# A change to a kernel

A Trainium2 kernel in Tile. Each change is traced through the code before it is run; then its result is given, and at the end why.

## The inputs

From the reference program:

~~~python
D_MODEL = 1024
BATCH = 1
SEQ = 256
DEPTH = 2
GRID_W = 64
CTX_LEN = 256
N_HEADS_NA = 8
HEAD_DIM_NA = 64
D_NA = N_HEADS_NA * HEAD_DIM_NA
WIN_R = 8
WIN_C = 16
Q_BLK_C = 16
HALO_C = Q_BLK_C + WIN_C
N_HEADS_SSD = 8
HEAD_DIM_SSD = 64
D_SSD = N_HEADS_SSD * HEAD_DIM_SSD
N_GROUPS_SSD = 2
D_STATE = 128
D_CONV = 5
CHUNK = 128
DT_MIN = 1e-3
DT_MAX = 1e-1
ROPE_BASE = 10000.0
D_MIX = D_NA + D_SSD
GN = N_GROUPS_SSD * D_STATE
CONV_CH = D_SSD + 2 * GN
OFF_K = D_NA
OFF_V = 2 * D_NA
OFF_Z = 3 * D_NA
OFF_XBC = OFF_Z + D_SSD
OFF_DT = OFF_XBC + CONV_CH
D_IN_PROJ = OFF_DT + 2 * N_HEADS_SSD
D_FF = 2816
N_EXPERTS = 8
TOP_K = 2
D_FF_EXPERT = 3584
N_DENSE = (DEPTH + 1) // 2
N_MOE = DEPTH // 2
DEEPNORM_ALPHA = (2.0 * DEPTH) ** 0.25
DEEPNORM_BETA = (8.0 * DEPTH) ** -0.25
LN_EPS = 1e-5
RMS_EPS = 1e-5
kernel_name = 'hybrid_natten_ssd_moe_deepnorm_dit'
_drawn_inputs = setup_inputs
def setup_inputs(seed: int = 0) -> dict:
    key = jax.random.key(seed)
    ks = jax.random.split(key, 24)
    f32 = jnp.float32
    nrm = lambda k, shape, s: jax.random.normal(k, shape, f32) * s
    dt0 = jnp.exp(jax.random.uniform(ks[11], (DEPTH, 2, N_HEADS_SSD), f32, math.log(DT_MIN), math.log(DT_MAX)))
    return {
        'x': nrm(ks[0], (BATCH, SEQ, D_MODEL), 1.0),
        'c': nrm(ks[1], (BATCH, D_MODEL), 1.0),
        'ctx': nrm(ks[2], (BATCH, CTX_LEN, D_MODEL), 1.0),
        'c_ctx': nrm(ks[3], (D_MODEL,), 1.0),
        'w_mod': nrm(ks[4], (DEPTH, D_MODEL, 6 * D_MODEL), 0.5 * D_MODEL ** -0.5),
        'b_mod': nrm(ks[5], (DEPTH, 6 * D_MODEL), 0.01),
        'w_in': nrm(ks[6], (DEPTH, D_MODEL, D_IN_PROJ), D_MODEL ** -0.5),
        'w_out': nrm(ks[7], (DEPTH, D_MIX, D_MODEL), DEEPNORM_BETA * D_MIX ** -0.5),
        'na_rpb': nrm(ks[8], (DEPTH, N_HEADS_NA, 2 * WIN_R - 1, 2 * WIN_C - 1), 0.1),
        'conv_w': nrm(ks[9], (DEPTH, D_CONV, CONV_CH), D_CONV ** -0.5),
        'conv_b': nrm(ks[10], (DEPTH, CONV_CH), 0.01),
        'dt_bias': dt0 + jnp.log(-jnp.expm1(-dt0)),
        'a_log': jnp.log(jax.random.uniform(ks[12], (DEPTH, 2, N_HEADS_SSD), f32, 1.0, 16.0)),
        'd_skip': 1.0 + nrm(ks[13], (DEPTH, N_HEADS_SSD), 0.01),
        'ssd_norm_w': 1.0 + nrm(ks[14], (DEPTH, D_SSD), 0.01),
        'ln_g': 1.0 + nrm(ks[15], (DEPTH, 2, D_MODEL), 0.01),
        'ln_b': nrm(ks[16], (DEPTH, 2, D_MODEL), 0.01),
        'ffn_w_gate': nrm(ks[17], (N_DENSE, D_MODEL, D_FF), D_MODEL ** -0.5),
        'ffn_w_up': nrm(ks[18], (N_DENSE, D_MODEL, D_FF), D_MODEL ** -0.5),
        'ffn_w_down': nrm(ks[19], (N_DENSE, D_FF, D_MODEL), DEEPNORM_BETA * D_FF ** -0.5),
        'router_w': nrm(ks[20], (N_MOE, D_MODEL, N_EXPERTS), D_MODEL ** -0.5),
        'moe_w_gate': nrm(ks[21], (N_MOE, N_EXPERTS, D_MODEL, D_FF_EXPERT), D_MODEL ** -0.5),
        'moe_w_up': nrm(ks[22], (N_MOE, N_EXPERTS, D_MODEL, D_FF_EXPERT), D_MODEL ** -0.5),
        'moe_w_down': nrm(ks[23], (N_MOE, N_EXPERTS, D_FF_EXPERT, D_MODEL), DEEPNORM_BETA * D_FF_EXPERT ** -0.5),
    }
def setup_inputs(seed=0):
    import zlib
    import numpy as np
    out = dict(_drawn_inputs(seed))
    spreads = {}
    factors = {'b_mod': 3.467, 'na_rpb': 8.0, 'conv_b': 7.844, 'd_skip': 8.0, 'ssd_norm_w': 7.823}
    for name, (base, spread) in spreads.items():
        noise = np.random.default_rng([zlib.crc32(name.encode()), seed]).standard_normal(out[name].shape)
        drawn = base * np.exp(spread * noise) if base else spread * noise
        out[name] = __import__('jax').numpy.asarray(drawn.astype(out[name].dtype))
    for name, factor in factors.items():
        out[name] = (out[name] * factor).astype(out[name].dtype)
    return out
~~~

## The kernel

This version passes the check below. Parts that the changes do not touch are left out, as marked.

~~~python
import itertools
import math
from contextlib import ExitStack
import numpy as np
import concourse.bass as bass
import concourse.tile as tile
from concourse import mybir
F32 = mybir.dt.float32
F32R = mybir.dt.float32r
I32 = mybir.dt.int32
AF = mybir.ActivationFunctionType
OP = mybir.AluOpType
# ... lines 13 to 15 left out
P = 128
D = 1024
NK = D // P
# ... lines 19 to 21 left out
HD = 64
WIN = 16
NEG = -1e30
ALPHA = (2.0 * DEPTH) ** 0.25
# ... lines 26 to 28 left out
NE = 8
# ... lines 30 to 33 left out
def constants():
    t = np.arange(P)
    le = (t[:, None] <= t[None, :]).astype(np.float32)
    lt = (t[:, None] < t[None, :]).astype(np.float32)
    cols = [np.eye(P, dtype=np.float32), le, lt, le.T, lt.T, np.ones((P, P), np.float32)]
# ... lines 39 to 42 left out
    cols.append(np.concatenate([mask, mask], axis=0))
# ... lines 44 to 55 left out
    cols.append(np.tile(np.arange(256, dtype=np.float32), (P, 1)))
    e = np.arange(NE)
    cols.append(np.tile((e[None, :] < e[:, None]).astype(np.float32).reshape(1, 64), (P, 1)))
    return np.ascontiguousarray(np.concatenate(cols, axis=1).astype(np.float32))
# ... lines 60 to 62 left out
class Build:
# ... lines 64 to 67 left out
        self.uid = 0
        self.filler = []
# ... lines 70 to 73 left out
    def pool(self, es, name, bufs, space=None, side=None):
        kw = dict(name=name, bufs=bufs, reuse_waits="tile")
        if space is not None:
            kw["space"] = space
            if space == DRAM:
                kw.pop("reuse_waits")
        if side is not None:
            kw["side"] = side
        return es.enter_context(self.tc.tile_pool(**kw))
    def bank(self, nm="acc"):
        self.uid += 1
        tag = self.tags.get(nm, "A")
        return self.ps.tile([P, 512], F32, tag=tag, bufs=self.banks[tag], name=f"{nm}{self.uid}")
    def tbank(self, nm="tr"):
        self.uid += 1
        tag = self.tags.get(nm, "T")
        return self.ps.tile([P, 512], F32, tag=tag, bufs=self.banks[tag], name=f"{nm}{self.uid}")
# ... lines 91 to 93 left out
        self.ps = self.pool(self.esps, "ps", 2, PSUM)
# ... lines 95 to 97 left out
    def split_unit(self, src, shape, nm="u"):
        nc = self.nc
        self.uid += 1
        hi = self.sp.tile(shape, F32R, tag="whi", name=f"{nm}h{self.uid}")
        lo = self.sp.tile(shape, F32R, tag="wlo", name=f"{nm}l{self.uid}")
# ... lines 103 to 105 left out
        eng.tensor_tensor(lo, src, hi, op=OP.subtract)
# ... lines 107 to 115 left out
    def drain(g):
        for _ in g:
            pass
# ... lines 119 to 121 left out
        live = [True] * len(parts)
# ... lines 123 to 129 left out
    def setup(self, es):
# ... lines 131 to 133 left out
        self.use_banks(dict(A=6, T=2), {})
        self.dram = self.pool(es, "dram", 1, DRAM)
        self.esraw = ExitStack()
        self.raw = self.pool(self.esraw, "raw", 3, side="right")
        self.modp = self.pool(es, "modp", 1)
        self.sp = self.pool(es, "sp", 4)
        self.small = self.pool(es, "small", 2)
# ... lines 141 to 145 left out
        self.ident = cA[:, C_ID:C_ID + P]
        self.le, self.lt = cA[:, C_LE:C_LE + P], cA[:, C_LT:C_LT + P]
        self.ge, self.gt = cA[:, C_GE:C_GE + P], cA[:, C_GT:C_GT + P]
        self.one = cA[:, C_ONE:C_ONE + P]
# ... lines 150 to 153 left out
        nc.scalar.activation(th, crow, AF.Tanh, scale=0.5)
        nc.vector.tensor_scalar(crow, crow, 0.5, None, op0=OP.mult)
        nc.vector.scalar_tensor_tensor(crow, th, 1.0, crow, op0=OP.add, op1=OP.mult)
        self.sT = cst.tile([P, NK, 32], F32, name="sT")
        nc.gpsimd.memset(self.sT, 0.0)
        tp = self.tbank()
        nc.tensor.transpose(tp[:, :16], crow, self.ident[:16, :16])
# ... lines 161 to 163 left out
        nc.gpsimd.dma_start(brows, a["b_mod"].rearrange("l (v p) -> (l v) p", p=P))
        tp = self.tbank()
        nc.tensor.transpose(tp[:, :96], brows, self.ident[:96, :96])
        bmod = cst.tile([P, 96], F32, name="bmod")
        nc.vector.tensor_copy(bmod, tp[:, :96])
        self.bmod = bmod.rearrange("p (l v j) -> p l v j", l=2, v=6)
# ... lines 170 to 176 stand in the diff
        nc, a, cst = self.nc, self.a, self.cst
        with ExitStack() as est:
            tmp = self.pool(est, "rtmp", 1, side="right")
            rows = tmp.tile([96, P], F32, name="rows")
            nc.gpsimd.dma_start(rows[0:32, :], a["ln_g"].rearrange("l i (j p) -> (l i j) p", p=P))
            nc.gpsimd.dma_start(rows[32:64, :], a["ln_b"].rearrange("l i (j p) -> (l i j) p", p=P))
# ... lines 183 to 186 left out
            tp = self.tbank()
            nc.tensor.transpose(tp[:, :88], rows[:88, :], self.ident[:88, :88])
            nc.tensor.transpose(tp[:, 128:208], crows, self.ident[:80, :80])
# ... lines 190 to 213 left out
    def mod_group(self, l, g, pool):
# ... lines 215 to 228 left out
        bm = pool.tile([P, 512], F32, tag="bm", name=f"bm{l}{g}")
        nc.vector.tensor_copy(bm, pm)
        tp = self.tbank()
        for cc in range(4):
            nc.tensor.transpose(tp[:, cc * P:(cc + 1) * P], bm[:, cc * P:(cc + 1) * P], self.ident)
        tv = tp.rearrange("p (cc i r) -> p cc i r", cc=4, r=32)
# ... lines 235 to 243 left out
    def col_rows(self, dst, cols, pool, plus=0.0, times=1.0):
        nc = self.nc
        self.uid += 1
        gc = pool.tile([P, 16], F32, tag="gc", name=f"gc{self.uid}")
        for i in range(2):
            nc.vector.tensor_scalar(gc[:, i * NK:(i + 1) * NK], cols[i], plus, times, op0=OP.add, op1=OP.mult)
        tp = self.tbank()
        nc.tensor.transpose(tp[:16, :P], gc, self.ident)
        gr = pool.tile([16, P], F32, tag="gr", name=f"gr{self.uid}")
        nc.vector.tensor_copy(gr, tp[:16, :P])
        nc.gpsimd.dma_start(dst.rearrange("s (j p) -> (s j) p", p=P), gr)
    def affine_cols(self, l, which, lnl=None, lni=None):
        nc = self.nc
        sh, sc = (0, 1) if which == 0 else (3, 4)
        m = self.modc[l]
        A = self.small.tile([P, 2, NK], F32, tag="affA", name=f"affA{l}{which}")
        Bc = self.small.tile([P, 2, NK], F32, tag="affB", name=f"affB{l}{which}")
# ... lines 261 to 269 left out
    def modulate(self, src, s, j, A, Bc, m, pooled=False):
        nc = self.nc
        self.uid += 1
        t = self.modp.tile([P, 256], F32, tag="mtmp", bufs=3, name=f"mt{self.uid}")
# ... lines 274 to 282 left out
    def to_mT(self, *args):
        self.drain(self.to_mT_steps(*args))
    def to_mT_steps(self, xh, s, A, Bc, m):
        nc = self.nc
        for j2 in range(4):
# ... lines 288 to 309 left out
        t = pool.tile([P, 6, GRID], F32, tag="bias", bufs=3, name=f"bias{l}{h}")
# ... lines 311 to 323 left out
        for i, ((ah, al), (bh, bl)) in enumerate(pairs):
# ... lines 325 to 330 left out
        ps = self.bank("fm")
# ... lines 332 to 335 left out
    def tm_block(self, raw, m, tts, inner=False):
# ... lines 337 to 350 left out
        ps = [self.bank("tm") for _ in tts]
# ... lines 352 to 356 left out
        for o, tt in zip(ps, tts):
# ... lines 358 to 365 left out
        tp = self.tbank()
        for tt in range(4):
# ... lines 368 to 370 left out
        tv = tp[:, :64].rearrange("p (t r h) -> p r t h", t=4, r=2)
# ... lines 372 to 375 left out
        nc.scalar.activation(e, e, AF.Exp, scale=-1.0)
# ... lines 377 to 389 left out
        tp = self.tbank()
# ... lines 391 to 398 left out
        tp = self.tbank()
# ... lines 400 to 421 left out
        tt0, nt = 2 * s0, 2 * ns
# ... lines 423 to 441 left out
            rt = pp.tile([P, 256], F32, tag="rt", bufs=1, name=f"rt{l}{ch}")
# ... lines 443 to 452 left out
    def mixer(self, l, m, esm, es_live, mix, fill, before_lat=None):
        nc, a, tc = self.nc, self.a, self.tc
        lat_only = l == 1
        tts = [2, 3] if lat_only else [0, 1, 2, 3]
        q0 = 256 if lat_only else 0
        w_in = a["w_in"][l]
        lp = self.pool(es_live, f"lv{l}", 1)
# ... lines 460 to 464 left out
        at = lp.tile([P, 2, 4, 8], F32, name=f"a{l}")
# ... lines 466 to 470 left out
        with ExitStack() as es:
# ... lines 472 to 474 left out
            if lat_only:
# ... lines 476 to 486 left out
                for f in self.filler:
                    self.drain(f)
# ... lines 489 to 540 left out
        self.use_banks(dict(A=6, T=2), {})
    def ssd(self, l, wk, lv, dtt, mix, tts):
# ... lines 543 to 546 left out
        def chunk_state(tt, r):
            xe = wk.tile([P, 8, HD], F32, tag="xe", name=f"xe{l}{tt}{r}")
# ... lines 549 to 557 left out
            t = wk.tile([P, 8, HD], F32, tag="st", bufs=6, name=nm)
# ... lines 559 to 561 left out
            t = wk.tile([P, 8, HD], F32, tag="st", bufs=6, name=nm)
# ... lines 563 to 581 left out
        for tt in tts:
# ... lines 583 to 616 left out
            for r in range(2):
                st = enter[(tt, r)]
# ... lines 619 to 640 left out
    def attention(self, l, wk, qT, kT, v, cmask, mix, tts, q0):
        nc = self.nc
        def scores(lat, tt, h, bias, sm):
# ... lines 644 to 646 left out
            sv = s[:, :nk * P]
# ... lines 648 to 665 left out
        def values(pair, h0, pTs):
# ... lines 667 to 672 left out
            for i, tt in enumerate(pair):
                self.uid += 1
                rs = wk.tile([P, 2, HD], F32, tag="rs", name=f"rs{self.uid}")
# ... lines 676 to 680 left out
            rb = wk.tile([P, 256], F32, tag="rb", name=f"rb{l}{pair[0]}{h0}")
# ... lines 682 to 688 left out
        sms, ps, pTs = {}, {}, {}
        for n in range(len(items) + 2):
            if n < len(items):
# ... lines 692 to 696 left out
                if i == 0 and lat:
                    bias = self.rpb_tile(l, h, wk, cmask)
                ps[n] = scores(lat, tt, h, bias if lat else None, sms[(tt,)])
            if 0 <= n - 1 < len(items):
                pair, h, i = items[n - 1]
                if i == 0:
                    pTs[h % 2] = self.sp.tile([P, 4, 256], F32, tag="whi", name=f"pT{l}{pair[0]}{h}")
                flip(pair[0] == 2, h, i, ps.pop(n - 1), pTs[h % 2])
                if h % 2 and i:
                    values(pair, h - 1, dict(pTs))
            if n % 2 == 1:
                yield
    @staticmethod
    def mix_o(l, mix, j):
        return mix[j][:, :512] if l == 0 else mix[2 + j // 2][:, (j % 2) * 256:(j % 2 + 1) * 256]
    def bcast(self, pool, src, tag, nm):
        t = pool.tile([P, D], F32, tag=tag, name=nm)
# ... lines 714 to 724 stand in the diff
        self.last_pow = nc.gpsimd.tensor_tensor(mv[:, 2:3], mv[:, 2:3], self.mhalf[:, 0:1], op=OP.pow)
        return mv[:, 0:1], mv[:, 2:3]
    def normalise(self, t, over=1.0, stats=None):
        nc = self.nc
        mean, rstd = stats or self.moments(t, over)
        self.uid += 1
        nb = self.small.tile([P, 1], F32, tag="nb", bufs=4, name=f"nb{self.uid}")
        nc.vector.scalar_tensor_tensor(nb, mean, -1.0, rstd, op0=OP.mult, op1=OP.mult)
        nc.scalar.activation(t, t, AF.Identity, scale=rstd, bias=nb)
    def mix_T(self, l, mix, tts, pool):
        nc = self.nc
        n = len(tts)
        mh = pool.tile([P, NK, n * P], F32R, name=f"mxh{l}")
        ml = pool.tile([P, NK, n * P], F32R, name=f"mxl{l}")
        for j in range(NK):
            if j < 4:
                o = self.mix_o(l, mix, j)
                nc.scalar.activation(mh[:, j, :], o, AF.Copy)
                nc.vector.tensor_tensor(ml[:, j, :], o, mh[:, j, :], op=OP.subtract)
            else:
                tp = self.tbank("mx")
                for i, tt in enumerate(tts):
                    nc.tensor.transpose(tp[:, i * P:(i + 1) * P], mix[tt][:, j * P:(j + 1) * P], self.ident)
                tv = tp[:, :n * P]
                w = self.normw[:, l, j - 4:j - 3]
                nc.scalar.activation(mh[:, j, :], tv, AF.Copy, scale=w)
# ... lines 751 to 757 stand in the diff
            hs = slice(half * 512, (half + 1) * 512)
            rw = self.load_cols(a["w_out"][l], half * 512, 512, "wo")
            for i, o in self.tm_block(rw, mx, range(n), inner=(half == 1)):
                tt = tts[i]
                t = ot(tt, f"ot{l}{tt}{half}")
# ... lines 763 to 769 stand in the diff
        if callable(pool):
            gb, bb = pool(a["ln_g"][l, i], a["ln_b"][l, i])
        else:
            gb = self.bcast(pool, a["ln_g"][l, i], "g0", f"lg{l}{i}")
            bb = self.bcast(pool, a["ln_b"][l, i], "g1", f"lb{l}{i}")
        for tt in tts:
            self.affine(xh[tt], dst[tt], gb, bb)
    def affine(self, x, dst, gb, bb):
        for half in range(2):
            hs = slice(half * 512, (half + 1) * 512)
            self.nc.gpsimd.tensor_tensor(dst[:, hs], x[:, hs], gb[:, hs], op=OP.mult)
            self.nc.gpsimd.tensor_tensor(dst[:, hs], dst[:, hs], bb[:, hs], op=OP.add)
    def ffn(self, m, pf, acc, after_ctx, at_lat, before_last, before_down):
# ... lines 783 to 796 left out
        def down(rd, nf, hts, tts, first, g=None):
# ... lines 798 to 830 left out
            hts = [tuple(pf.tile([P, 512], F32R, tag=f"h{x}", bufs=5, name=f"h{x}{f0}_{c}") for x in "hl")
                   for c in range(nf)]
# ... lines 833 to 855 left out
        for tt in tts:
# ... lines 857 to 866 left out
    def route_weights(self, A, Bc, rwt, pm):
# ... lines 868 to 870 left out
        rb = pm.tile([P, NK, NE], F32, name="rb")
        part = pm.tile([P, 2, NE], F32, name="rpart")
        rs = pm.tile([P, 2, NE], F32, name="rsum")
        pick = pm.tile([P, NE], F32, name="rpick")
# ... lines 875 to 878 left out
        tp = self.tbank()
# ... lines 880 to 883 left out
    def route(self, x, stats, rwt, pm):
        nc = self.nc
        rw, rs, pick, ci = rwt
        self.iota = ci[:, 0:256]
        tri = ci[:, 256:320].rearrange("p (a b) -> p a b", a=NE)
        T = lambda shape, nm, dt=F32: pm.tile(shape, dt, name=nm)
        with ExitStack() as e2:
            pr = self.pool(e2, "rt", 1)
            hT = pr.tile([P, NK, 256], F32, name="hT")
            for j4 in range(2):
                for i in range(2):
                    tp = self.bank("hr")
                    for jj in range(4):
                        j = j4 * 4 + jj
                        nc.tensor.transpose(tp[:, jj * P:(jj + 1) * P], x[i][:, j * P:(j + 1) * P], self.ident)
                    nc.scalar.activation(hT[:, j4 * 4:j4 * 4 + 4, i * P:(i + 1) * P],
                                         tp.rearrange("p (j t) -> p j t", j=4), AF.Copy)
            lp = self.tbank("lg")
            for k in range(NK):
                g = k % 4
                nc.tensor.matmul(lp[32 * g:32 * g + 32, :256], rw[:, k, :], hT[:, k, :], start=(k < 4), stop=(k >= 4))
            lgT = pr.tile([P, 256], F32, name="lgT")
            nc.scalar.activation(lgT, lp[:, :256], AF.Copy)
            lp = self.tbank("lg")
# ... lines 908 to 946 stand in the diff
            nc.vector.tensor_tensor(comb, comb, sel, op=OP.mult)
            nc.vector.tensor_reduce(sc[:, 1], comb, AX.X, OP.add)
            nc.vector.reciprocal(sc[:, 2], sc[:, 1])
            nc.vector.tensor_tensor(comb, comb, bc2(sc[:, 2]), op=OP.mult)
            self.tap("lg", lg)
            self.tap("comb", comb)
            self.tap("pos", pos)
        yield
    def route_turns(self, rt, pm):
        nc = self.nc
        sel, comb, pos, cnt = rt
        num = self.iota[:, 0:NE]
        T = lambda shape, nm, dt=F32: pm.tile(shape, dt, name=nm)
        key, rank, oh = T([P, NE], "key"), T([P, NE], "rank"), T([P, NE, NE], "oh")
        sq = [P, NE, NE]
        nc.vector.scalar_tensor_tensor(key, cnt, 8.0, num, op0=OP.mult, op1=OP.subtract)
# ... lines 963 to 967 left out
        sw, turn = T(sq, "sw"), T([P, NE], "turn", I32)
# ... lines 969 to 981 left out
        nc.vector.scalar_tensor_tensor(cap, cap, float(P), few, op0=OP.add, op1=OP.add)
        rest, mx = T([P, NE + 1], "rest", I32), T([P, 1], "kmx")
        nc.vector.tensor_tensor(few, cnt, cap, op=OP.subtract)
        nc.vector.tensor_reduce(mx, few, AX.X, OP.max)
        nc.vector.tensor_copy(rest[:, :NE], few)
        nc.vector.tensor_copy(rest[:, NE:], mx)
        later = T([P, 2, NE], "later")
        nc.vector.tensor_tensor(later, pos, cap[:, None, :].to_broadcast([P, 2, NE]), op=OP.subtract)
        return by_turn, turn, rest, (sel, comb, later)
    def moe_raw(self, src, nm):
        self.uid += 1
        n, f = src.shape[0] // P, src.shape[1]
        self.raw_turn.append(self.raw_turn.pop(0))
        pool = self.mraw[self.raw_turn[-1]]
        t = pool.tile([P, n, f], F32, tag="mraw", name=f"{nm}{self.uid}")
        self.nc.sync.dma_start(t, src.rearrange("(k p) f -> p k f", p=P))
        return t
# ... lines 999 to 1051 stand in the diff
            J["ws"].append(ws)
            yield
    def mm(self, o, xs, wh, wl, first, last):
        nc = self.nc
        n = len(xs)
        if isinstance(xs[0], tuple):
            self.mm3(o, [(x, (wh[i], wl[i])) for i, x in enumerate(xs)], first, last)
            return
        for i, x in enumerate(xs):
# ... lines 1061 to 1069 left out
    def jobs(self, M, todo, J0=None, side=None):
        nc, a, pj = self.nc, self.a, M["pj"]
        g2, acc = M["g2"], M["acc"]
# ... lines 1073 to 1077 left out
        def gate_up(J, c, which):
            src = a["moe_w_gate" if which == 0 else "moe_w_up"][0]
            os = [self.bank("gu") for _ in J["xe"]]
            for kq in range(2):
                rw = self.moe_raw(weights(src, J["e"], kq * 512, (kq + 1) * 512, c * 512, (c + 1) * 512), "mg")
                for kk in range(2):
                    self.pool_share = 1 if J is J0 and c == 0 and which == 0 else 3
                    wh, wl = self.split_unit(rw[:, 2 * kk:2 * kk + 2, :], [P, 2, 512])
                    k0 = kq * 4 + kk * 2
                    for o, xe in zip(os, J["xe"]):
                        self.mm(o, [self.chunk(xe, k0 + i) for i in range(2)],
                                [wh[:, i, :] for i in range(2)], [wl[:, i, :] for i in range(2)], k0 == 0, k0 == 6)
                    self.tick()
            return os
        def act(J, c, g, u):
            hs = []
            for q, w in enumerate(J["w"]):
                h = pj.tile([P, 512], F32, tag="h", bufs=3, name=f"h{J['nm']}{c}{q}")
                if w == P:
# ... lines 1097 to 1103 stand in the diff
                    nc.scalar.activation(h[:w], h[:w], AF.Silu)
                    nc.vector.tensor_tensor(h[:w], h[:w], t, op=OP.mult)
                hs.append(h)
            return hs
        def flip(J, c, hs):
            out = []
            for q, (h, w) in enumerate(zip(hs, J["w"])):
                tp = self.tbank("hT")
                for jj in range(4):
                    nc.tensor.transpose(tp[:, jj * w:(jj + 1) * w], h[:w, jj * P:(jj + 1) * P], self.ident[:w, :w])
                tv = tp[:, :4 * w].rearrange("p (j s) -> p j s", j=4)
                hh = pj.tile([P, 4, P], F32R, tag="hh", bufs=3, name=f"hh{J['nm']}{c}{q}")
                if w == P:
                    hl = pj.tile([P, 4, P], F32R, tag="hl", bufs=2, name=f"hl{J['nm']}{c}{q}")
                    hi, lo = hh, hl
                    out.append((hh, hl))
                else:
                    hi, lo = hh[:, :, :w], hh[:, :, w:]
# ... lines 1122 to 1125 left out
        def down(J, c, hT):
# ... lines 1127 to 1147 left out
            for kq in range(2):
                rd = self.moe_raw(weights(src, J["e"], c * 512 + kq * 256, c * 512 + (kq + 1) * 256, 0, D), "md")
                us = [None, None]
                order = [(kk, half) for kk in range(2) for half in range(2)]
                if c == nch - 1 and kq == 1:
                    order = [(kk, half) for half in range(2) for kk in range(2)]
                for kk, half in order:
                    us[kk] = us[kk] or self.split_unit(rd[:, kk, :], [P, D])
                    wh, wl = us[kk]
                    jj = kq * 2 + kk
                    hs = slice(half * 512, (half + 1) * 512)
                    self.mm(J["y"][half], [self.chunk(hT[0], jj)], [wh[:, hs]], [wl[:, hs]],
                            c == 0 and jj == 0, c == nch - 1 and jj == 3)
        def evac(J):
            if J["side"]:
# ... lines 1163 to 1169 stand in the diff
                                               op0=OP.mult, op1=OP.mult)
        def scatter(J):
            for y, pT in zip(J["ys"], J["pT"]):
                for half in range(2):
                    hs = slice(half * 512, (half + 1) * 512)
                    yh, yl = self.split_unit(y[:, hs], [P, 512])
                    for i in range(2):
                        o = self.tbank("sc")
                        nc.tensor.matmul(o, pT[:, i * P:(i + 1) * P], yh, start=True, stop=False)
                        nc.tensor.matmul(o, pT[:, i * P:(i + 1) * P], yl, start=False, stop=True)
                        nc.vector.tensor_tensor(acc[i][:, hs], acc[i][:, hs], o, op=OP.add)
        few = [n for n in range(len(todo)) if todo[n][2][0][1] < P]
        steps, put = [], 0
        for n in range(len(todo)):
            if n not in few or side is None:
# ... lines 1185 to 1196 left out
        J = {n: {} for n in [*range(len(todo)), "side"]}
        if J0 is not None:
            J[0] = J0
        else:
            first = (0, todo[0]) if todo else ("side", side)
            self.drain(self.slots(J[first[0]], M, *first[1], f"t0_{self.uid}_", not todo))
        prev, late = None, None
        for n, c in steps + [(None, None)]:
# ... lines 1205 to 1215 left out
                scatter(J[late])
                late = None
            if prev is not None:
                down(J[pn], pc, hT)
                if pc == nch - 1:
# ... lines 1221 to 1230 stand in the diff
    def run(self):
        es0 = ExitStack()
        with es0:
            self.setup(es0)
            self.body()
            self.esraw.close()
            self.esps.close()
    def body(self):
        nc, a, tc = self.nc, self.a, self.tc
        stop = self.stop
        modp = self.modp
        tts = [0, 1, 2, 3]
        esm = ExitStack()
        mp = self.pool(esm, "m0", 1, side="right")
        m = (mp.tile([P, NK, 512], F32R, name="mhi0"), mp.tile([P, NK, 512], F32R, name="mlo0"))
        with ExitStack() as e1:
# ... lines 1247 to 1259 left out
            self.drain(self.mod_group(0, 0, modp))
            with tc.high_priority():
                A, Bc = self.affine_cols(0, 0)
# ... lines 1263 to 1270 left out
        with ExitStack() as eX:
# ... lines 1272 to 1285 left out
            mx = self.mix_T(0, mix, tts, self.pool(esx, "mx0", 1, side="right"))
        eR = ExitStack()
        rl = self.pool(eR, "resl", 1)
        resl = {tt: rl.tile([P, D], F32, name=f"res{tt}") for tt in (2, 3)}
        eA = ExitStack()
        accl = self.pool(eA, "accl", 1)
        acc = {tt: accl.tile([P, D], F32, tag=f"al{tt}", name=f"acc{tt}") for tt in (2, 3)}
# ... lines 1293 to 1296 left out
        A, Bc = self.affine_cols(0, 1, 0, 0)
        with ExitStack() as eO:
            po = self.pool(eO, "po0", 1)
            ot = lambda tt, nm: po.tile([P, 512], F32, tag="ot", bufs=2, name=nm)
# ... lines 1301 to 1309 left out
        for tt in tts:
# ... lines 1311 to 1314 left out
        acc.update({tt: pa.tile([P, D], F32, name=f"acc{tt}") for tt in (0, 1)})
        g2 = {}
# ... lines 1317 to 1326 left out
        def after_ctx():
            self.drain(self.close_layer(acc, [0, 1]))
# ... lines 1329 to 1332 left out
        A, Bc = cols1[0]
        self.filler = [self.close_layer(acc, [2, 3])]
        for tt in tts:
# ... lines 1336 to 1343 left out
        def before_lat(two):
            for f in self.filler:
                self.drain(f)
            self.filler = [self.to_mT_steps([acc[2], acc[3]], 1, A, Bc, m)]
            def rows(gain, bias):
                for i, src in enumerate((gain, bias)):
                    nc.scalar.dma_start(two[:, i, :], src.partition_broadcast(P))
                return two[:, 0, :], two[:, 1, :]
            return lambda: self.ln_affine(0, 1, [2, 3], acc, resl, rows)
        eE = ExitStack()
        pe = self.pool(eE, "pe", 1)
        rwt = self.route_load(pe)
        tts = [2, 3]
        mix = {tt: accl.tile([P, D], F32, tag=f"al{tt}", name=f"mix1{tt}") for tt in tts}
# ... lines 1358 to 1364 stand in the diff
        for tt in tts:
            self.tap(f"mix1{tt}", mix[tt])
        if stop in ("proj1", "mix1"):
            esm.close()
            eE.close()
            eA.close()
            eR.close()
            return
# ... lines 1373 to 1423 stand in the diff
                eA.close()
# ... lines 1425 to 1443 stand in the diff
                              for p in [2, 3, 4, 5, 6, 7, 1]]
                with tc.issue_after(gate.ins), tc.issue_after(powed.ins):
                    cols = [0, 2, 3, 4, 5, 6, 7]
                    self.jobs(M, [(turn[t], p, [(0, P if p < 5 else 64)], bt) for t, p in enumerate(cols)], J0,
                              (turn[7], 1, [(0, P), (P, 64)], bt))
                n = nc.values_load(rest[0:1, NE:], min_val=-P, max_val=256)
                with tc.If(n > 0):
                    for e in range(NE):
                        n = nc.values_load(rest[0:1, e:e + 1], min_val=-192, max_val=256)
                        with tc.If(n > 0):
                            self.jobs(M, [], None, (e, e, [(0, P), (P, 64)], later))
            with ExitStack() as eL:
                pa = self.pool(eL, "pa2", 1)
                gb = self.bcast(pa, a["ln_g"][1, 1], "gb", "gb")
                bb = self.bcast(pa, a["ln_b"][1, 1], "bb", "bb")
                for i, t in enumerate(al):
                    mean, rstd = self.moments(t, ALPHA)
# ... lines 1461 to 1492 left out
~~~

## The check

Each version is built for the chip and then run in the instruction-level simulator with its race detector on. The run must end, and the outputs must be finite and agree with the reference within bounds. A version can fail by a data race, a semaphore race, a deadlock, NaN or inf, wrong values, a read of memory that it has not written, or a refusal by the build. The simulator fills memory that was never written with NaN and refuses most reads of bytes that still belong to an earlier tile. Tile gives a tile its slot at its first write; tiles of one tag take their slots in the order in which the code first writes them, while other ready work may be reordered; a deadlock over slots is found when the kernel is built. The race detector takes semaphore waits and drains, with what follows from them, as order. Queue order serves between TensorE's matmuls and transposes, except in the row-tile case below; on another engine it does not order a compute instruction's write after an earlier compute instruction's read, whatever the distance. It also counts as data races, when nothing orders them, two engines on one PSUM bank and 32-partition quadrant, reads included; two matmuls from different row tiles of one tiling mode into one bank and quadrant; and two Pool instructions in which different Q7 cores both read or both write the same 16 partitions, the cores being counted from each operand's start partition. A wait on an engine's compute instruction covers its earlier compute instructions. Most reads of SBUF or PSUM bytes last written under another tensor's name are refused, padding included.

## Change 1, to the kernel above

~~~diff
--- before.py
+++ after.py
@@ -170,7 +170,6 @@
         est.close()
         self.modc = [cst.tile([P, 6, 2, NK], F32, name=f"modc{l}") for l in range(2)]
         self.grow = [self.dram.tile([2, 2, D], F32, name=f"grow{l}") for l in range(2)]
-        self.hrow = self.dram.tile([2, D], F32, name="hrow")
         self.cscr = [self.dram.tile([64, P], F32, name=f"cscr{l}") for l in range(2)]
         self.rscr = [self.dram.tile([64 * (RHD * RW + 1)], F32, name=f"rscr{l}") for l in range(2)]
     def setup_rows(self):
@@ -714,11 +713,14 @@
         self.nc.sync.dma_start(t, src.partition_broadcast(P))
         return t
     def moments(self, t, over=1.0):
-        nc = self.nc
         self.uid += 1
         st = self.small.tile([P, 2, 6], F32, tag="bst", bufs=4, name=f"bst{self.uid}")
         for i in range(2):
-            nc.vector.bn_stats(st[:, i, :], t[:, i * 512:(i + 1) * 512])
+            self.nc.vector.bn_stats(st[:, i, :], t[:, i * 512:(i + 1) * 512])
+        return self.moments_of(st, over)
+    def moments_of(self, st, over=1.0):
+        nc = self.nc
+        self.uid += 1
         mv = self.small.tile([P, 4], F32, tag="mv", bufs=4, name=f"mv{self.uid}")
         nc.vector.bn_aggr(mv[:, 0:2], st)
         nc.vector.tensor_scalar(mv[:, 2:3], mv[:, 1:2], LN_EPS / over ** 2, None, op0=OP.add)
@@ -751,7 +753,7 @@
                 nc.vector.scalar_tensor_tensor(ml[:, j, :], tv, w, mh[:, j, :].bitcast(F32),
                                                op0=OP.mult, op1=OP.subtract)
         return mh, ml
-    def out_proj(self, l, mx, tts, resid, ot, dst, g):
+    def out_proj(self, l, mx, tts, resid, ot, dst, g, each=False):
         nc, a = self.nc, self.a
         n = len(tts)
         for half in range(2):
@@ -763,7 +765,7 @@
                 nc.vector.tensor_tensor(t, o, g[tt // 2][:, hs], op=OP.mult)
                 nc.vector.scalar_tensor_tensor(dst[tt][:, hs], resid[tt][:, hs], ALPHA, t,
                                                op0=OP.mult, op1=OP.add)
-                if half == 1:
+                if half == 1 or each:
                     yield tt
     def ln_affine(self, l, i, tts, xh, dst, pool):
         nc, a = self.nc, self.a
@@ -908,39 +910,34 @@
             for i in range(2):
                 nc.tensor.matmul(lp[:, i * NE:(i + 1) * NE], lgT[:, i * P:(i + 1) * P], pick, start=True, stop=True)
             yield
-            sel, comb, pos = [T([P, 2, NE], n) for n in ("sel", "comb", "pos")]
+            sel, comb = [T([P, 2, NE], n) for n in ("sel", "comb")]
             lg = pr.tile([P, 2, NE], F32, name="lg")
-            cnt = T([P, NE], "cnt")
             gt, eq = [pr.tile([P, 2, NE, NE], F32, name=n) for n in ("gt", "eq")]
             sc = pr.tile([P, 3, 2], F32, name="sc")
             bc2 = lambda ap: ap[:, :, None].to_broadcast([P, 2, NE])
-            nrs = pr.tile([P, 2], F32, name="nrs")
-            for i, (mean, rstd) in enumerate(stats):
-                nc.vector.tensor_scalar(nrs[:, i:i + 1], rstd, -1.0, None, op0=OP.mult)
-                nc.vector.scalar_tensor_tensor(lg[:, i], rs[:, 1], mean, lp[:, i * NE:(i + 1) * NE],
-                                               op0=OP.mult, op1=OP.subtract)
-                nc.vector.scalar_tensor_tensor(lg[:, i], lg[:, i], nrs[:, i:i + 1], rs[:, 0],
+            sh = pr.tile([P, 2, NE], F32, name="sh")
+            for i, (nb, rstd) in enumerate(stats):
+                nc.vector.scalar_tensor_tensor(sh[:, i], rs[:, 1], nb, rs[:, 0], op0=OP.mult, op1=OP.add)
+            for i, (nb, rstd) in enumerate(stats):
+                nc.vector.scalar_tensor_tensor(lg[:, i], lp[:, i * NE:(i + 1) * NE], rstd, sh[:, i],
                                                op0=OP.mult, op1=OP.add)
-            for i in range(2):
-                me = lg[:, i, :, None].to_broadcast([P, NE, NE])
-                ot = lg[:, i, None, :].to_broadcast([P, NE, NE])
-                nc.vector.tensor_tensor(gt[:, i], ot, me, op=OP.is_gt)
-                nc.vector.tensor_tensor(eq[:, i], ot, me, op=OP.is_equal)
-                nc.vector.tensor_tensor(eq[:, i], eq[:, i], tri, op=OP.mult)
+            me = lg[:, :, :, None].to_broadcast([P, 2, NE, NE])
+            ot = lg[:, :, None, :].to_broadcast([P, 2, NE, NE])
+            nc.vector.tensor_tensor(gt, ot, me, op=OP.is_gt)
+            nc.vector.tensor_tensor(eq, ot, me, op=OP.is_equal)
+            nc.vector.tensor_tensor(eq, eq, tri[:, None].to_broadcast([P, 2, NE, NE]), op=OP.mult)
             nc.vector.tensor_tensor(gt, gt, eq, op=OP.add)
             nc.vector.tensor_reduce(sel, gt, AX.X, OP.add)
             nc.vector.tensor_scalar(sel, sel, 1.5, None, op0=OP.is_lt)
             pp = self.tbank("pos")
-            sv = sel.rearrange("p i e -> p (i e)")
-            nc.tensor.matmul(pp[:, 0:16], self.lt, sv, start=True, stop=True)
-            nc.tensor.matmul(pp[:, 16:32], self.one, sv, start=True, stop=True)
-            yield
-            rk = pr.tile([P, 4, NE], F32, name="rk")
-            nc.vector.tensor_copy(rk.rearrange("p i e -> p (i e)"), pp[:, 0:32])
-            nc.vector.tensor_copy(pos[:, 0], rk[:, 0])
-            nc.vector.tensor_tensor(pos[:, 1], rk[:, 1], rk[:, 2], op=OP.add)
-            nc.vector.tensor_tensor(cnt, rk[:, 2], rk[:, 3], op=OP.add)
+            nc.tensor.matmul(pp[:, :2 * NE], self.lt, sel.rearrange("p i e -> p (i e)"), start=True, stop=False)
+            nc.tensor.matmul(pp[:, NE:2 * NE], self.one, sel[:, 0], start=False, stop=True)
+            for i in range(2):
+                nc.tensor.matmul(pp[:, 2 * NE:3 * NE], self.one, sel[:, i], start=(i == 0), stop=(i == 1))
+            pos, cnt = T([P, 2, NE], "pos"), T([P, NE], "cnt")
+            self.ranked = nc.vector.tensor_copy(pos.rearrange("p i e -> p (i e)"), pp[:, 0:2 * NE])
             yield sel, comb, pos, cnt
+            nc.vector.tensor_copy(cnt, pp[:, 2 * NE:3 * NE])
             nc.vector.tensor_reduce(sc[:, 0], lg, AX.X, OP.max)
             nc.vector.tensor_tensor(comb, lg, bc2(sc[:, 0]), op=OP.subtract)
             nc.scalar.activation(comb, comb, AF.Exp)
@@ -999,53 +996,54 @@
     def slots(self, J, M, e, col, tiles, rt, nm, side=False):
         nc, pj = self.nc, M["pj"]
         sel, comb, pos = rt[:3]
-        pt = M["pjs"] if side else pj
+        pt = M["pjs"] if side else M["pjx"][M["turn"] % 2]
+        M["turn"] += 1
         J.update(e=e, nm=nm, pT=[], ws=[], xe=[], w=[w for _, w in tiles], side=side)
         for s0, w in tiles:
             sfx = f"s{s0}" if side else ""
-            nb = 1 if side else 2
             nt = f"{nm}{s0}"
             io = self.iota[:, None, s0:s0 + w].to_broadcast([P, P // w, w])
-            pick = [pj.tile([P, P], F32R, tag=f"pick{i}", bufs=1, name=f"pick{nt}{i}") for i in range(2)]
+            pick = [pj.tile([P, P], F32, tag=f"pick{i}", bufs=1, name=f"pick{nt}{i}") for i in range(2)]
             for i in range(2):
                 nc.vector.tensor_scalar(pick[i].rearrange("p (a s) -> p a s", s=w), io, pos[:, i, col:col + 1], sel[:, i, col:col + 1],
                                         op0=OP.is_equal, op1=OP.mult)
             if w == P:
-                xe = tuple(pt.tile([P, NK, P], F32R, tag=f"xe{x}{sfx}", bufs=nb, name=f"xe{x}{nt}") for x in "hl")
+                xe = tuple(pt.tile([P, NK, P], F32R, tag=f"xe{x}{sfx}", bufs=1, name=f"xe{x}{nt}") for x in "hl")
                 hi, lo = xe
             else:
-                xe = pt.tile([P, NK, P], F32R, tag=f"xe{sfx}" if side else "xeh", bufs=nb, name=f"xe{nt}")
+                xe = pt.tile([P, NK, P], F32R, tag=f"xe{sfx}" if side else "xeh", bufs=1, name=f"xe{nt}")
                 hi, lo = xe[:, :, :w], xe[:, :, w:]
-            parts = ((hi, M["xh"]), (lo, M["xl"]))
             for q in range(2):
-                js = slice(q * 4, q * 4 + 4)
-                tp = None
-                for n, (dst, x) in enumerate(parts):
-                    if w == P or n == 0:
-                        tp = self.tbank("xe")
-                    for jj in range(4):
-                        j = q * 4 + jj
-                        o = tp[:, jj * P:jj * P + w] if w == P else tp[:, jj * P + n * w:jj * P + (n + 1) * w]
-                        for i in range(2):
-                            nc.tensor.matmul(o, x[i][:, j * P:(j + 1) * P], pick[i][:, :w],
-                                             start=(i == 0), stop=(i == 1))
-                    if w == P or n == 1:
-                        dst = dst if w == P else xe
-                        tv = tp.rearrange("p (j s) -> p j s", j=4)
-                        if n == 0:
-                            nc.scalar.activation(dst[:, js, :], tv, AF.Copy)
+                tp = self.tbank("xe")
+                for jj in range(4):
+                    j = q * 4 + jj
+                    for i in range(2):
+                        nc.tensor.matmul(tp[:, jj * w:(jj + 1) * w], M["xn"][i][:, j * P:(j + 1) * P], pick[i][:, :w],
+                                         start=(i == 0), stop=(i == 1))
+                for j2 in range(2):
+                    t = self.modp.tile([P, 256], F32, tag="mtmp", bufs=3, name=f"xt{nt}{q}{j2}")
+                    t = t.rearrange("p (j s) -> p j s", j=2)[:, :, :w]
+                    for n in range(2):
+                        j = q * 4 + j2 * 2 + n
+                        A, Bc = [v[:, 1, j:j + 1] for v in M["cols"]]
+                        o = tp[:, (j % 4) * w:(j % 4 + 1) * w]
+                        if n:
+                            nc.scalar.activation(t[:, n], o, AF.Identity, scale=A, bias=Bc)
                         else:
-                            nc.vector.tensor_copy(dst[:, js, :], tv)
-                        yield
+                            nc.vector.tensor_scalar(t[:, n], o, A, Bc, op0=OP.mult, op1=OP.add)
+                    js = slice(q * 4 + j2 * 2, q * 4 + j2 * 2 + 2)
+                    nc.scalar.activation(hi[:, js, :], t, AF.Copy)
+                    nc.vector.tensor_tensor(lo[:, js, :], t, hi[:, js, :], op=OP.subtract)
+                yield
             tp = self.tbank("pt")
             for i in range(2):
-                nc.tensor.transpose(tp[:, i * P:(i + 1) * P], pick[i].bitcast(F32), self.ident)
+                nc.tensor.transpose(tp[:, i * P:(i + 1) * P], pick[i], self.ident)
             for i in range(2):
-                nc.tensor.matmul(tp[:, 256:257], pick[i].bitcast(F32), comb[:, i, col:col + 1],
+                nc.tensor.matmul(tp[:, 256:257], pick[i], comb[:, i, col:col + 1],
                                  start=(i == 0), stop=(i == 1))
-            pT = pt.tile([P, 256], F32R, tag=f"pT{sfx}", bufs=nb, name=f"pT{nt}")
+            pT = pt.tile([P, 256], F32R, tag=f"pT{sfx}", bufs=1, name=f"pT{nt}")
             nc.scalar.activation(pT, tp[:, :256], AF.Copy)
-            ws = pt.tile([P, 1], F32, tag=f"ws{sfx}", bufs=nb, name=f"ws{nt}")
+            ws = pt.tile([P, 1], F32, tag=f"ws{sfx}", bufs=1, name=f"ws{nt}")
             nc.vector.tensor_copy(ws, tp[:, 256:257])
             J["xe"].append(xe)
             J["pT"].append(pT)
@@ -1097,7 +1095,7 @@
                     nc.scalar.activation(h, g[q], AF.Silu)
                     nc.vector.tensor_tensor(h, h, u[q], op=OP.mult)
                 else:
-                    t = pj.tile([64, 512], F32, tag="hu", bufs=1, name=f"hu{J['nm']}{c}{q}")
+                    t = self.modp.tile([P, 512], F32, tag="bm", name=f"hu{J['nm']}{c}{q}")[:64]
                     for d, o in ((h[:w], g[q]), (t, u[q])):
                         nc.scalar.activation(d, o[w:], AF.Copy)
                         nc.vector.tensor_tensor(d, d, o[:w], op=OP.add)
@@ -1163,7 +1161,7 @@
                 for y, ws in zip(J["ys"], J["ws"]):
                     nc.vector.scalar_tensor_tensor(y, y, ws, g2, op0=OP.mult, op1=OP.mult)
                 return
-            J["ys"] = [pj.tile([P, D], F32, tag="ys", bufs=1, name=f"ys{J['nm']}")]
+            J["ys"] = [M["pjx"][1].tile([P, D], F32, tag="ys", name=f"ys{J['nm']}")]
             for half in range(2):
                 hs = slice(half * 512, (half + 1) * 512)
                 nc.vector.scalar_tensor_tensor(J["ys"][0][:, hs], J["y"][half], J["ws"][0], g2[:, hs],
@@ -1221,10 +1219,14 @@
                     evac(J[pn])
                     late = pn
             if n is not None:
+                if c == 1 and n == 0:
+                    self.filler.append(M["close"]())
                 if c == 3 and n != "side" and n + 1 < len(todo):
+                    if n == 0:
+                        M["swap"](0)
                     self.filler.append(self.slots(J[n + 1], M, *todo[n + 1], f"t{n + 1}_{self.uid}_"))
                     if n + 1 in few[:1] and side is not None:
-                        M["swap"]()
+                        M["swap"](1)
                         self.filler.append(self.slots(J["side"], M, *side, f"s{self.uid}_", True))
                 prev = (n, c, h)
         scatter(J[late])
@@ -1358,7 +1360,6 @@
         with ExitStack() as eM:
             self.mixer(1, m, esm, eM, mix, [self.mod_group(1, 1, modp), self.mod_group(1, 2, modp)], before_lat)
         cols2 = self.affine_cols(1, 1, 1, 0)
-        self.col_rows(self.hrow, [t[:, 1, :] for t in cols2], modp)
         rwt = self.route_weights(*cols2, rwt, pe)
         g2 = pe.tile([P, D], F32, name="g2")
         nc.sync.dma_start(g2, self.grow[1][1, 1, :].partition_broadcast(P))
@@ -1373,51 +1374,49 @@
         esx = ExitStack()
         mx = self.mix_T(1, mix, tts, self.pool(esx, "mx1", 1, side="right"))
         with eE:
-            self.mraw = [self.pool(eE, "mrawa", 7)]
+            self.mraw = [self.pool(eE, "mrawa", 8)]
             self.raw_turn = [0]
             eX = ExitStack()
             px = self.pool(eX, "px", 1)
             ot = lambda tt, nm: accl.tile([P, 512], F32, tag=f"al{tt}", name=nm)
             g1 = self.bcast(px, self.grow[1][0, 1, :], "g1", "g11")
-            ra, rb = [self.bcast(px, self.hrow[i], f"r{i}", f"r{i}") for i in range(2)]
-            gen = self.out_proj(1, mx, tts, resl, ot, resl, {1: g1})
-            stats = [self.moments(resl[next(gen)])]
-            eM = ExitStack()
-            eM.enter_context(tc.manual_schedule(engines={mybir.EngineType.DVE}))
-            stats += [self.moments(resl[tt]) for tt in gen]
+            gen = self.out_proj(1, mx, tts, resl, ot, resl, {1: g1}, True)
+            sts = {tt: self.small.tile([P, 2, 6], F32, tag="bst", bufs=4, name=f"bst1{tt}") for tt in tts}
+            for n, tt in enumerate(gen):
+                if n == 2:
+                    eM = ExitStack()
+                    eM.enter_context(tc.manual_schedule(engines={mybir.EngineType.DVE}))
+                if n < 2:
+                    nc.vector.bn_stats(sts[tt][:, 0, :], resl[tt][:, :512])
+            for tt in tts:
+                nc.vector.bn_stats(sts[tt][:, 1, :], resl[tt][:, 512:])
+            stats = []
+            for tt in tts:
+                mean, rstd = self.moments_of(sts[tt])
+                nb = self.small.tile([P, 1], F32, tag="nb", bufs=4, name=f"nb1{tt}")
+                stats.append((mean, nb, rstd))
             powed = self.last_pow
+            for mean, nb, rstd in stats:
+                nc.vector.scalar_tensor_tensor(nb, mean, -1.0, rstd, op0=OP.mult, op1=OP.mult)
+            stats = [(nb, rstd) for _, nb, rstd in stats]
             esx.close()
             self.esraw.close()
             al = [resl[2], resl[3]]
             hl = self.pool(eE, "hl", 1, side="right")
-            xhi = [hl.tile([P, D], F32R, name=f"xhi{i}") for i in range(2)]
-            xlo = [hl.tile([P, D], F32R, name=f"xlo{i}") for i in range(2)]
+            xn = [hl.tile([P, D], F32, name=f"xn{i}") for i in range(2)]
             routing = self.route(al, stats, rwt, pe)
-            h2 = [self.sp.tile([P, D], F32, tag="whi", name=f"h2{i}") for i in range(2)]
-            def centre(i):
-                nc.vector.scalar_tensor_tensor(h2[i], al[i], stats[i][0], ra, op0=OP.subtract, op1=OP.mult)
-            def scale(i):
-                nc.vector.scalar_tensor_tensor(h2[i], h2[i], stats[i][1], rb, op0=OP.mult, op1=OP.add)
-                nc.scalar.activation(xhi[i], h2[i], AF.Copy)
             with eM:
                 next(routing)
-                centre(0)
-                scale(0)
-                next(routing)
-                centre(1)
+                for t, x, (nb, rstd) in zip(xn, al, stats):
+                    nc.scalar.activation(t, x, AF.Identity, scale=rstd, bias=nb)
                 rt = next(routing)
-                scale(1)
-                gate = nc.vector.tensor_tensor(xlo[1], h2[1], xhi[1], op=OP.subtract)
-            nc.gpsimd.tensor_tensor(xlo[0], h2[0], xhi[0], op=OP.subtract)
+                gate = self.ranked
             self.drain(routing)
             gb, bb = [self.bcast(accl, a[n][1, 0], f"al{tt}", f"{n}10") for n, tt in (("ln_g", 2), ("ln_b", 3))]
             def close_norm():
-                for t, st in zip(al, stats):
-                    self.normalise(t, stats=st)
+                for t, x in zip(al, xn):
+                    self.affine(x, t, gb, bb)
                     yield
-                    self.affine(t, t, gb, bb)
-                    yield
-            self.filler = [close_norm()]
             eX.close()
             if stop == "route":
                 eE.close()
@@ -1425,19 +1424,24 @@
                 eR.close()
                 return
             with ExitStack() as eJ:
-                pj = self.pool(eJ, "pj", 2)
-                self.mraw.append(self.pool(eJ, "mrawb", 1, side="right"))
-                eB = ExitStack()
-                self.mraw.append(self.pool(eB, "mrawc", 2, side="right"))
-                self.raw_turn = [0, 0, 0, 0, 0, 0, 0, 1, 2, 2]
-                def swap():
-                    eB.close()
-                    self.raw_turn = [i for i in self.raw_turn if i < 2]
-                    M["pjs"] = self.pool(eJ, "pjs", 1, side="right")
+                pj = self.pool(eJ, "pj", 1)
+                eB = [ExitStack(), ExitStack()]
+                self.mraw.append(self.pool(eB[0], "mrawb", 2))
+                self.mraw.append(self.pool(eJ, "mrawc", 1, side="right"))
+                self.mraw.append(self.pool(eB[1], "mrawd", 2, side="right"))
+                self.raw_turn = [0, 0, 0, 0, 0, 0, 0, 0, 2, 3, 3, 1, 1]
+                def swap(n):
+                    eB[n].close()
+                    self.raw_turn = [i for i in self.raw_turn if i != (1, 3)[n]]
+                    if n:
+                        M["pjs"] = self.pool(eJ, "pjs", 1, side="right")
+                    else:
+                        M["pjx"].append(self.pool(eJ, "pjb", 1))
                 ys = lambda: [accl.tile([P, D], F32, tag=f"al{tt}", name=f"yss{tt}") for tt in tts]
-                M = dict(pj=pj, xh=xhi, xl=xlo, g2=g2, acc=al, ys=ys, swap=swap)
+                M = dict(pj=pj, xn=xn, cols=cols2, g2=g2, acc=al, ys=ys, swap=swap, pjx=[pj], turn=0, close=close_norm)
                 J0 = {}
-                self.drain(self.slots(J0, M, 0, 0, [(0, P)], rt, "t0_"))
+                with tc.high_priority():
+                    self.drain(self.slots(J0, M, 0, 0, [(0, P)], rt, "t0_"))
                 bt, turns, rest, later = self.route_turns(rt, pe)
                 sp = (mybir.EngineType.SP,)
                 turn = [0] + [nc.values_load(turns[0:1, p:p + 1], engines=sp, min_val=0, max_val=NE - 1)
~~~

### Trace

1. The hunks, in the diff's order.
 - `hrow` in DRAM goes.
 - `moments` splits off `moments_of`, with tags bst and mv.
 - `out_proj` gains `each`.
 - `route` gets new logit algebra, 4-D compares, rank sums made in PSUM, and a later `cnt`.
 - `slots` gets F32 picks, a gather from `xn`, affine columns through `mtmp`, bufs=1, and pools chosen by `M["turn"]`.
 - `act` takes its temporary from modp tag `bm`; `ys` moves to `pjx[1]`.
 - `jobs` appends `close` at n=0, c=1, and calls `swap(0)` at n=0 and `swap(1)` where the slots of the first 64-wide job are appended.
 - The body gets split statistics, `xn`, and the pools mrawa to mrawd, pj, pjb and pjs.

2. Removed `hrow`: its readers `ra` and `rb` go in the same diff. `col_rows` stays for its other uses.

3. Statistics. With `each=True` the generator yields (half 0, tt 2), (0,3), (1,2), (1,3). Trips n=0 and 1 call `bn_stats(sts[tt][:, 0, :])` on columns 0:512 just written. Manual DVE order opens at n=2. After the loop, half 1 is read for both tiles, and both halves of `st` are written before `bn_aggr`. `last_pow` is then the second pow. The two `nb` tiles fit 4 slots and are written after both pows are traced.

4. Logits. The old value is (rs1*mean - raw)*(-rstd) + rs0. The new one is raw*rstd + (rs1*nb + rs0) with nb = -mean*rstd, which is equal. `ot` is [P,2,8,8] with a zero step, so three free dimensions; the Trainium skill gives tensor_tensor three 3-D patterns, with partitions carried separately. `tri[:, None]` has a matching shape.

5. Rank sums in bank `pp`. The first matmul has start=True over columns 0:16. The second, without start, adds one@sel0 to columns 8:16, whose written bits are set. The third starts on 16:24, clears the bank's bits and keeps its data; the fourth accumulates on 16:24. So pos[1] = lt@sel1 + one@sel0 and cnt = both sums, as before. Does the late start harm columns 0:16? They take no further matmul, so no.

6. Yields: one after the `lg` matmuls, one giving `rt`. The body calls `next` twice, then drains. `cnt` is written after the yield but during `self.drain(routing)`, before `route_turns` reads it. `self.ranked` is set before `gate` takes it.

7. Gather. `o` = xn^T pick, then A*o + Bc on the feature partition; `cols2` holds the LN-folded columns that made `hrow`. An empty slot now holds Bc instead of 0. Its `ws` is 0 and its row of pT is 0, so its contribution is 0 and finite. For w=64 the view `t` is [P,2,128][:,:,:64], and hi and lo fill both halves of `xe`. ACT and DVE both read bank `tp`; it is one tile, so the dependency tracker orders the pair. `xn` is written once and never overwritten.

8. `close_norm`: al = xn*gb + bb on Pool, equal to the old normalise plus affine. It is appended at n=0, c=1, ahead of job 1's slots; the first scatter comes after job 0's last chunk. The lines of `tick` are left out.

9. `hu` in modp tag `bm` is [P,512] cut to 64 partitions. It is wholly written by the ACT copy before DVE reads it, and only one is open at a time. `ys` uses `pjx[1]`, which exists from `swap(0)` at c=3, before job 0's evac.

10. Space. On the left, mrawb (16 KiB) closes and pjb (xe 8, pT 1, ys 4 KiB) follows. On the right, mrawd (16 KiB) closes and pjs (8+1+4+1 KiB and ws) follows. Both fit what they replace. The whole total cannot be formed.

11. Slots per job. Does `M["pjx"][M["turn"] % 2]` always alternate between neighbouring jobs? The increment `M["turn"] += 1` stands outside the `if side` choice. `cols` = [0,2,3,4,5,6,7] gives n=0..3 at 128 and n=4,5,6 at 64, so few=[4,5,6]. Calls: J0 turn 0 pj; J1 turn 1 pjb; J2 turn 2 pj; J3 turn 3 pjb; J4 turn 4 pj. At n=3, c=3 the side slots are appended behind J4's: turn 5, pool pjs. J5, appended at n=4, c=3, gets turn 6: pj. J6 gets turn 7: pjb. So J4 and J5 both take tags `xeh`, `pT` and `ws` of pj, each bufs=1. The old code had two buffers there.

12. Is that a mere delay? J5's slots are appended after chunk 3 of J4, and `self.tick()` in the following gate_up traces them while J4 still has gate_up chunks (nch is 3584/512 = 7) reading `xeh`, and `scatter(J4)` reading pT, all traced later. J5's first `hi` write must wait for J4's `gate_up` c=6. Meanwhile J5 fills mtmp: q0 takes two tiles, q1 the third, and the fourth finds no slot of 3. So q1's `tp` keeps one of the two T banks. The `pt` bank is next in the tag, and its copy to `pT` waits for `scatter(J4)`. Both T banks are held.

13. Can J4 go on? `flip` needs `tbank("hT")`, which is tag T and comes later in first-write order. Its `down` needs the flip. The `whi`/`wlo` units of `down` (4 slots) are written before those of gate_up c=6 and stay held until their matmuls run. So gate_up c=6 lacks weights, `xeh` is not released, and the T banks stay held: a cycle. The exact pace of `tick` and the step order with side are left out; the cycle rests on the slots being traced within J4's remaining chunks.

14. For the alternating pairs (J2 against J0), scatter(J0) is traced early in J1, before J2's slots at c=3, so no cycle arises there.

15. Weighing: the arithmetic, written bits and first writes close. The open fault is the unconditional turn count, which puts J4 and J5 in one single-buffer pool with the reader behind the waiter. The forecast is a slot deadlock found at build; hidden pacing lines leave some doubt.

Verdict before the run: it deadlocks (chance of passing: 35 in 100).

### Result

The version deadlocked.

~~~text
DeadlockException: Deadlock detected!
Tile xet5_1570_0_13901 (needed by I-13914, InstActivation from kernel.py::1035) is waiting for a slot of tag 'xeh' of pool 'pj' (bufs=1); all of that tag's slots are held by xet4_1350_0_12324.
Tile pTt5_1570_0_13963 (needed by I-13964, InstActivation from kernel.py::1045) is waiting for a slot of tag 'pT' of pool 'pj' (bufs=1); all of that tag's slots are held by pTt4_1350_0_12390.
Tile hT1581_13975 (needed by I-13976, InstMatmult from kernel.py::1111) is waiting for a slot of tag 'T' of pool 'ps' (bufs=2); all of that tag's slots are held by pt1579_13958, xe1576_13929.
Tile xtt5_1570_011_13943 (needed by I-13944, InstTensorScalarPtr from kernel.py::1033) is waiting for a slot of tag 'mtmp' of pool 'modp' (bufs=3); all of that tag's slots are held by xtt5_1570_000_13911, xtt5_1570_001_13916, xtt5_1570_010_13938.
Tile uh1598_14068 (needed by I-14070, InstActivation from kernel.py::103) is waiting for a slot of tag 'whi' of pool 'sp' (bufs=4); all of that tag's slots are held by uh1590_14030, uh1591_14038, uh1593_14048, uh1594_14056.
Tile mg1631_14316 (needed by I-14317, InstDMACopy from kernel.py::994) is waiting for a slot of tag 'mraw' of pool 'mrawa' (bufs=8); all of that tag's slots are held by md1612_14207, md1615_14225, mg1597_14066, mg1600_14096, mg1606_14136, mg1609_14166, mg1619_14244, mg1622_14262.
If the tiles on a line above must be live at the same time, raise bufs= for their tag or give some of them another tag.
  line 1493, in kernel: with tile.TileContext(nc, schedule_with_timeline_sim=True) as tc:
~~~

## Trying a fix

Step 11 found it, and steps 12 and 13 gave the cycle. The message matches: xet5 and pTt5 wait for xet4 and pTt4 in pj, and hT1581 waits behind pt1579 and xe1576. The repair is to exclude side calls from the turn count, so that J5 takes pjb.

~~~diff
--- before.py
+++ after.py
@@ -998,5 +998,6 @@
         sel, comb, pos = rt[:3]
         pt = M["pjs"] if side else M["pjx"][M["turn"] % 2]
-        M["turn"] += 1
+        if not side:
+            M["turn"] += 1
         J.update(e=e, nm=nm, pT=[], ws=[], xe=[], w=[w for _, w in tiles], side=side)
         for s0, w in tiles:
~~~

J0 to J6 now alternate strictly: J4 in pj, J5 in pjb, J6 in pj. J5 then waits for J3 and J6 for J4, whose scatters are likely traced before the new slots. Both pools already hold the same tags, so no pool grows. Left are faults that the deadlock may have hidden: a race around the shared mtmp or bm tiles, or another slot wait in the left-out step order. A pass is likelier than not. Chance of passing: 77 in 100.

The patched version passed the check.

The run confirms that skipping side calls cures the slot deadlock; the patched version was not run on a chip. The change keeps its alternating pools. Choosing the pool by job index would also serve. "Both pools already hold the same tags" is too wide: it is true of `xeh`, `xel`, `pT` and `ws`, while `ys` is in `pjb` alone, and the picks, `h`, `hh` and `hl` are in `pj` alone. That J3's and J4's scatters come early rested on left-out lines.

## Why change 1 failed

The deciding rule, given by the check, is that a tile takes its slot at its first write and that tiles of one tag are first written in code order. Before the change, `nb = 1 if side else 2` gave the `xe`, `pT` and `ws` tags of the jobs outside the side job a second buffer in `pj`, and the side job had tags and a pool of its own for these tiles, so no count of calls mattered.

On a chip. The build stops while the instructions are being ordered, so no program exists and nothing reaches a chip.

The trace in hindsight. The verdict was right, and steps 11 and 12 decided it.

Step 6 is short by one: "one after the `lg` matmuls, one giving `rt`" omits the `yield` that ends `route`, so there are three; the drain takes it.

Step 13 names "gate_up c=6". The lines of `tick` and of the step order are left out, and the message does not give the chunk at which the `whi` units first ran out. The result settles the doubt about pacing: J5's slots were traced within J4's chunks. The patched version keeps the other hunks of change 1 and passes, which agrees with the closings in steps 2 to 10, though no run tested one of those hunks alone.

To carry over. When double buffering by bufs=2 is replaced by alternating single-buffer pools on a counter, list every caller that advances the counter, side jobs included, and check which jobs that are live together fall on one pool and tag. Sharing the single buffer is only a wait where the earlier job's last use needs, itself or through the work before it, nothing that the later job holds and nothing that has to come behind the later job's waiting write, as a later tile of one tag does in code order; it is a deadlock where that use needs, itself or through the work before it, a slot that the later job holds while its write waits, as J4's uses did here.
